# A change to a kernel

A Trainium2 kernel in Tile. Each change is traced through the code before it is run; then its result is given, and at the end why.

## The reference

~~~python
import numpy as np
def setup_inputs():
    return {
        "x": np.random.randn(8192, 8192).astype(np.float32),
        "k": 1,
    }
def reference(x: np.ndarray, k: int) -> np.ndarray:
    return np.rot90(x, k)
import numpy as _np_drawn
_drawn = setup_inputs
def setup_inputs():
    _np_drawn.random.seed(146725708)
    return _drawn()
~~~

## The kernel

This version passes the check below.

~~~python
import copy
import concourse.bass as bass
import concourse.tile as tile
from concourse import mybir
P = 128
R = 1024
T = R // P
W = 4096
G = 4
J = W // (G * P)
CH = G * P
F = G * R
SLOTS = T * J - 1
END = T // 2
H = 2
LAND = 2
OUTS = 3
LINE = 1024
HEAD = 224
def whole_reads(nc):
    for fn in nc.m.functions:
        for block in fn.blocks:
            for n, ins in enumerate(block.instructions):
                if not isinstance(ins, mybir.InstDMACopy):
                    continue
                src = ins.ins[0]
                ap = [list(d) for d in src.ap]
                if len(ap) == 3 and ap[2][0] == 1 and ap[1][0] == ap[2][1]:
                    ap = [ap[0], [1, 1], [1, ap[1][1] * ap[2][1]]]
                    block.instructions[n] = copy.replace(
                        ins,
                        ins=[copy.replace(src, ap=ap)],
                        ant_dge_precooked=False,
                    )
def slot(kk, t, j):
    at = t * J + j if kk % 2 == 0 else J + t + j * T
    return (at + kk // 2 * (J + 1)) % SLOTS
def kernel_body(tc: tile.TileContext, x: bass.AP, k: bass.AP, out: bass.AP):
    nc = tc.nc
    assert k == 1, f"only k=1 supported, got {k}"
    nc.at_finalize(whole_reads)
    N, M = x.shape
    dt = x.dtype
    macros = [(r0, c0) for r0 in range(0, N, R) for c0 in range(0, M, W)]
    KK = len(macros)
    n_out = KK * J
    n_load = KK * T
    assert T == J
    outs = [(kk, range(T), [j]) for kk in range(KK - 1) for j in range(J)]
    wide = T // END
    for t in range(0, T, END):
        for j in range(0, J, wide):
            outs.append((KK - 1, range(t, t + END), range(j, j + wide)))
    assert len(outs) == n_out
    order = [(kk, a, b) for kk in range(KK) for a in range(T) for b in range(J)]
    for i, (kk, t, j) in enumerate(order):
        if i >= SLOTS:
            pk, pj, pt = order[i - SLOTS]
            assert slot(kk, t, j) == slot(pk, pt, pj)
    with tc.tile_critical():
        head = nc.alloc_sbuf_tensor("head", [P, HEAD], dt)
        ident, scratch = head[:, :P], head[:, P : P + 1]
        bufs = [nc.alloc_sbuf_tensor(f"buf{i}", [P, F], dt) for i in range(LAND + OUTS)]
        ring = nc.alloc_sbuf_tensor("ring", [P, SLOTS * CH], dt)
        for b in bufs:
            assert nc.lookup_mloc(b).addr % LINE == 0
        ps = [
            nc.alloc_psum_tensor(f"ps{h}", [P, F // H], mybir.dt.float32)
            for h in range(H)
        ]
        s_id = nc.alloc_semaphore("s_id")
        s_land = [nc.alloc_semaphore(f"s_land{i}") for i in range(LAND + OUTS)]
        s_store = [nc.alloc_semaphore(f"s_store{i}") for i in range(LAND + OUTS)]
        s_rev = nc.alloc_semaphore("s_rev")
        s_first = nc.alloc_semaphore("s_first")
        s_half = nc.alloc_semaphore("s_half")
        s_ev = nc.alloc_semaphore("s_ev")
        def load_buf(m):
            if m < T:
                return m % (LAND + OUTS)
            return LAND + 2 if m == T else (m - T - 1) % LAND
        def out_buf(n):
            e = n - (n_out - J)
            if e < 0:
                return LAND + (n + 1) % OUTS
            ends = [load_buf(n_load - 2)]
            ends += [LAND + (n_out - J + i + 1) % OUTS for i in range(OUTS)]
            ends += [load_buf(n_load - 1)]
            return ends[e % len(ends)]
        pieces, rev = {}, {}
        done = 0
        for m in range(n_load):
            kk, t = divmod(m, T)
            got = []
            if m >= T:
                full = (s_half, H * (m - T + 1))
                first = (s_first, m - T + 2)
            else:
                full = None
                first = (s_first, 1) if t == T - 1 else None
            begin = wide if kk == KK - 1 else 1
            cuts = [0, begin, J - 1, J] if t == T - 1 else [0, J - 1, J]
            if m < T - 1:
                cuts = [0, J]
            for lo, hi in zip(cuts[:-1], cuts[1:]):
                got.append((lo, hi, first if hi == J else full if lo == 0 else None))
                done += 1
                for j in range(lo, hi):
                    rev[m, j] = done
            pieces[m] = got
        def runs(kk, t, lo, hi):
            at = [slot(kk, t, j) for j in range(lo, hi)]
            i = 0
            while i < len(at):
                n = 1
                step = at[i + 1] - at[i] if i + 1 < len(at) else 1
                if step > 0:
                    while i + n < len(at) and at[i + n] - at[i + n - 1] == step:
                        n += 1
                else:
                    step = 1
                yield lo + i, n, at[i], step
                i += n
        def load(e, m):
            r0, c0 = macros[m // T]
            b = load_buf(m)
            e.dma_start(
                out=bufs[b][:], in_=x[r0 + m % T * P : r0 + (m % T + 1) * P, c0 : c0 + W]
            ).then_inc(s_land[b], 16)
        def uses_before(n_or_m, buf):
            return sum(buf(i) == buf(n_or_m) for i in range(n_or_m))
        for m in range(LAND + OUTS):
            load(nc.sync, m)
        with nc.Block() as block:
            @block.gpsimd
            def _(e):
                e.memset(ident, 0.0).then_inc(s_id, 1)
                e.wait_ge(s_id, 1)
                e.affine_select(
                    out=ident,
                    in_=ident,
                    compare_op=mybir.AluOpType.not_equal,
                    fill=1.0,
                    base=0,
                    pattern=[[-1, P]],
                    channel_multiplier=1,
                ).then_inc(s_id, 1)
            @block.sync
            def _(e):
                for m in range(LAND + OUTS, n_load):
                    last = [i for i in range(m) if load_buf(i) == load_buf(m)]
                    e.wait_ge(s_rev, rev[last[-1], J - 1])
                    load(e, m)
                for b in range(LAND + OUTS):
                    n = sum(out_buf(i) == b for i in range(n_out))
                    if n:
                        e.wait_ge(s_store[b], 16 * n)
            @block.vector
            def _(e):
                for m in range(n_load):
                    kk, t = divmod(m, T)
                    b = load_buf(m)
                    a = bufs[b][:].rearrange("p (j c) -> p j c", c=CH)
                    e.wait_ge(s_land[b], 16 * (uses_before(m, load_buf) + 1))
                    for lo, hi, wait in pieces[m]:
                        if wait:
                            e.wait_ge(*wait)
                        for j, n, at, step in runs(kk, t, lo, hi):
                            v = ring[:, at * CH : (at + (n - 1) * step + 1) * CH]
                            i = e.tensor_copy(
                                out=bass.AP(
                                    tensor=v.tensor,
                                    offset=v.offset,
                                    ap=[v.ap[0], [step * CH, n], [1, CH]],
                                ),
                                in_=a[:, j : j + n, ::-1],
                            )
                        i.then_inc(s_rev, 1)
            @block.tensor
            def _(e):
                seen = {}
                def wait(sem, n):
                    if seen.get(sem, 0) < n:
                        seen[sem] = n
                        e.wait_ge(sem, n)
                e.wait_ge(s_id, 2)
                for n, (kk, ts, js) in enumerate(outs):
                    blocks = [(j, g) for j in reversed(js) for g in range(G)]
                    half = len(blocks) // H
                    rows = len(ts) * P
                    def transpose(t, b):
                        j, g = blocks[b]
                        if n:
                            wait(s_ev, H * (n - 1) + b // half + 1)
                        wait(s_rev, rev[kk * T + t, j])
                        at = slot(kk, t, j) * CH + g * P
                        f = b % half * rows + (t - ts[0]) * P
                        i = e.transpose(
                            ps[b // half][:, f : f + P], ring[:, at : at + P], ident
                        )
                        if t == ts[-1] and b % half == half - 1:
                            i.then_inc(s_half, 1)
                        elif t == ts[0] and b == len(blocks) - 1:
                            i.then_inc(s_first, 1)
                    order = [(t, b) for b in range(len(blocks)) for t in ts]
                    if js[0] == 0:
                        order.sort()
                    for t, b in order:
                        transpose(t, b)
            @block.scalar
            def _(e):
                e.wait_ge(s_id, 2)
                e.copy(scratch, ident[:, :1])
                for n, (kk, ts, js) in enumerate(outs):
                    r0, c0 = macros[kk]
                    rows = len(ts) * P
                    b = out_buf(n)
                    for h in range(H):
                        if h == 0:
                            stores = uses_before(n, out_buf)
                            loads = [i for i in range(n_load) if load_buf(i) == b]
                            if stores:
                                e.wait_ge(s_store[b], 16 * stores)
                            elif loads:
                                e.wait_ge(s_rev, rev[loads[-1], J - 1])
                        e.wait_ge(s_half, H * n + h + 1)
                        e.copy(
                            bufs[b][:, h * F // H : (h + 1) * F // H], ps[h][:]
                        ).then_inc(s_ev, 1)
                    top = M - c0 - (js[-1] + 1) * CH
                    e.wait_ge(s_ev, H * (n + 1))
                    e.dma_start(
                        out=out[
                            top : top + len(js) * CH, r0 + ts[0] * P : r0 + ts[0] * P + rows
                        ].rearrange("(g m) f -> m g f", m=P),
                        in_=bufs[b][:].rearrange("m (g f) -> m g f", f=rows),
                    ).then_inc(s_store[b], 16)
_INS = ['x', 'k']
_OUTS = [((8192, 8192), 'float32')]
_NUMBERS = {'k': 1}
def kernel(**inputs):
    import numpy as _np
    import concourse.bacc as _bacc
    import concourse.tile as _tile
    from concourse import mybir as _mybir
    from concourse.bass_utils import run_bass_kernel_spmd as _run
    nc = _bacc.Bacc("TRN2", target_bir_lowering=False, num_devices=1)
    arrays, args = {}, []
    for name in _INS:
        if name in _NUMBERS:
            args.append(_NUMBERS[name])
            continue
        a = _np.ascontiguousarray(inputs[name])
        if a.dtype.kind in "iu":
            a = a.astype(_np.int64)
        arrays[f"in_{name}_dram"] = a
        args.append(nc.dram_tensor(f"in_{name}_dram", a.shape, _mybir.dt.from_np(a.dtype), kind="ExternalInput").ap())
    for i, (shape, dtype) in enumerate(_OUTS):
        dt = _mybir.dt.from_np(_np.dtype(dtype))
        args.append(nc.dram_tensor(f"out_{i}_dram", shape, dt, kind="ExternalOutput").ap())
    with _tile.TileContext(nc) as tc:
        kernel_body(tc, *args)
    r = _run(nc, [arrays], core_ids=[0])
    got = tuple(r.results[0][f"out_{i}_dram"] for i in range(len(_OUTS)))
    return got[0]
~~~

## The check

Each version is built for the chip and then run in the instruction-level simulator with its race detector on. The run must end, and the outputs must be finite and agree with the reference within bounds. A version can fail by a data race, a semaphore race, a deadlock, NaN or inf, wrong values, a read of memory that it has not written, or a refusal by the build. The simulator fills memory that was never written with NaN and refuses most reads of bytes that still belong to an earlier tile. Tile gives a tile its slot at its first write; tiles of one tag take their slots in the order in which the code first writes them, while other ready work may be reordered; a deadlock over slots is found when the kernel is built. The race detector takes semaphore waits and drains, with what follows from them, as order. Queue order serves between TensorE's matmuls and transposes, except in the row-tile case below; on another engine it does not order a compute instruction's write after an earlier compute instruction's read, whatever the distance. It also counts as data races, when nothing orders them, two engines on one PSUM bank and 32-partition quadrant, reads included; two matmuls from different row tiles of one tiling mode into one bank and quadrant; and two Pool instructions in which different Q7 cores both read or both write the same 16 partitions, the cores being counted from each operand's start partition. A wait on an engine's compute instruction covers its earlier compute instructions. Most reads of SBUF or PSUM bytes last written under another tensor's name are refused, padding included.

## Change 1, to the kernel above

~~~diff
--- before.py
+++ after.py
@@ -15,6 +15,8 @@
 H = 2
 LAND = 2
 OUTS = 3
+FEW = 16
+LEFT = 4
 LINE = 1024
 HEAD = 224
 def whole_reads(nc):
@@ -52,6 +54,19 @@
         for j in range(0, J, wide):
             outs.append((KK - 1, range(t, t + END), range(j, j + wide)))
     assert len(outs) == n_out
+    n_few = n_out - J + 2
+    kk, ts, js = outs[n_few]
+    assert len(js) == 2 and END * P * H * G == F
+    blocks = [(j, g * P, P) for j in reversed(js) for g in range(G)]
+    few = [[(js[-1], g * P // 2 + h * FEW, P // 2) for g in range(G)] for h in range(H)]
+    outs[n_few] = (kk, ts, js, few)
+    outs.insert(n_few + 1, (kk, ts, js, [blocks[2 : 2 + G], blocks[2 + G :]]))
+    n_out += 1
+    def halves(n):
+        if len(outs[n]) == 4:
+            return outs[n][3]
+        blocks = [(j, g * P, P) for j in reversed(outs[n][2]) for g in range(G)]
+        return [blocks[: len(blocks) // H], blocks[len(blocks) // H :]]
     order = [(kk, a, b) for kk in range(KK) for a in range(T) for b in range(J)]
     for i, (kk, t, j) in enumerate(order):
         if i >= SLOTS:
@@ -75,16 +90,17 @@
         s_first = nc.alloc_semaphore("s_first")
         s_half = nc.alloc_semaphore("s_half")
         s_ev = nc.alloc_semaphore("s_ev")
+        s_few = nc.alloc_semaphore("s_few")
         def load_buf(m):
             if m < T:
                 return m % (LAND + OUTS)
             return LAND + 2 if m == T else (m - T - 1) % LAND
         def out_buf(n):
-            e = n - (n_out - J)
+            e = n - (KK * J - J)
             if e < 0:
                 return LAND + (n + 1) % OUTS
             ends = [load_buf(n_load - 2)]
-            ends += [LAND + (n_out - J + i + 1) % OUTS for i in range(OUTS)]
+            ends += [LAND + (KK * J - J + i + 1) % OUTS for i in range(OUTS)]
             ends += [load_buf(n_load - 1)]
             return ends[e % len(ends)]
         pieces, rev = {}, {}
@@ -151,8 +167,29 @@
                     last = [i for i in range(m) if load_buf(i) == load_buf(m)]
                     e.wait_ge(s_rev, rev[last[-1], J - 1])
                     load(e, m)
+                kk, ts, js, _ = outs[n_few]
+                b = out_buf(n_few)
+                top = M - macros[kk][1] - (js[-1] + 1) * CH
+                left = macros[kk][0] + ts[0] * P
+                rows = len(ts) * P
+                for h in range(H):
+                    e.wait_ge(s_ev, H * n_few + h + 1)
+                    for at in (0, 2 * FEW):
+                        for d in range(LEFT):
+                            first = top + h * FEW + at + d
+                            e.dma_start(
+                                out=bass.AP(
+                                    tensor=out.tensor,
+                                    offset=out[first : first + 1, left : left + 1].offset,
+                                    ap=[[LEFT * M, FEW // LEFT], [4 * FEW * M, G], [1, rows]],
+                                ),
+                                in_=bufs[b][
+                                    at + d : at + FEW : LEFT, h * F // H : (h + 1) * F // H
+                                ].rearrange("m (g f) -> m g f", f=rows),
+                            ).then_inc(s_few, 16)
+                e.wait_ge(s_few, 16 * 2 * H * LEFT)
                 for b in range(LAND + OUTS):
-                    n = sum(out_buf(i) == b for i in range(n_out))
+                    n = sum(out_buf(i) == b and i != n_few for i in range(n_out))
                     if n:
                         e.wait_ge(s_store[b], 16 * n)
             @block.vector
@@ -184,35 +221,37 @@
                         seen[sem] = n
                         e.wait_ge(sem, n)
                 e.wait_ge(s_id, 2)
-                for n, (kk, ts, js) in enumerate(outs):
-                    blocks = [(j, g) for j in reversed(js) for g in range(G)]
-                    half = len(blocks) // H
+                for n, (kk, ts, js, *_) in enumerate(outs):
+                    parts = halves(n)
                     rows = len(ts) * P
-                    def transpose(t, b):
-                        j, g = blocks[b]
+                    def transpose(t, h, b):
+                        j, off, width = parts[h][b]
                         if n:
-                            wait(s_ev, H * (n - 1) + b // half + 1)
+                            wait(s_ev, H * (n - 1) + h + 1)
                         wait(s_rev, rev[kk * T + t, j])
-                        at = slot(kk, t, j) * CH + g * P
-                        f = b % half * rows + (t - ts[0]) * P
+                        at = slot(kk, t, j) * CH + off
+                        f = b * rows + (t - ts[0]) * P
                         i = e.transpose(
-                            ps[b // half][:, f : f + P], ring[:, at : at + P], ident
+                            ps[h][:width, f : f + P], ring[:, at : at + width], ident
                         )
-                        if t == ts[-1] and b % half == half - 1:
+                        if t == ts[-1] and b == len(parts[h]) - 1:
                             i.then_inc(s_half, 1)
-                        elif t == ts[0] and b == len(blocks) - 1:
+                        elif t == ts[0] and h == H - 1 and b == len(parts[h]) - 1:
                             i.then_inc(s_first, 1)
-                    order = [(t, b) for b in range(len(blocks)) for t in ts]
+                    order = [
+                        (t, h, b) for h in range(H) for b in range(len(parts[h])) for t in ts
+                    ]
                     if js[0] == 0:
                         order.sort()
-                    for t, b in order:
-                        transpose(t, b)
+                    for t, h, b in order:
+                        transpose(t, h, b)
             @block.scalar
             def _(e):
                 e.wait_ge(s_id, 2)
                 e.copy(scratch, ident[:, :1])
-                for n, (kk, ts, js) in enumerate(outs):
+                for n, (kk, ts, js, *_) in enumerate(outs):
                     r0, c0 = macros[kk]
+                    parts = halves(n)
                     rows = len(ts) * P
                     b = out_buf(n)
                     for h in range(H):
@@ -224,16 +263,22 @@
                             elif loads:
                                 e.wait_ge(s_rev, rev[loads[-1], J - 1])
                         e.wait_ge(s_half, H * n + h + 1)
+                        width = parts[h][0][2]
+                        f = len(parts[h]) * rows
                         e.copy(
-                            bufs[b][:, h * F // H : (h + 1) * F // H], ps[h][:]
+                            bufs[b][:width, h * F // H : h * F // H + f], ps[h][:width, :f]
                         ).then_inc(s_ev, 1)
-                    top = M - c0 - (js[-1] + 1) * CH
+                    if n == n_few:
+                        continue
+                    groups = sum(len(part) for part in parts)
+                    top = M - c0 - js[0] * CH - groups * P
+                    left = r0 + ts[0] * P
                     e.wait_ge(s_ev, H * (n + 1))
                     e.dma_start(
-                        out=out[
-                            top : top + len(js) * CH, r0 + ts[0] * P : r0 + ts[0] * P + rows
-                        ].rearrange("(g m) f -> m g f", m=P),
-                        in_=bufs[b][:].rearrange("m (g f) -> m g f", f=rows),
+                        out=out[top : top + groups * P, left : left + rows].rearrange(
+                            "(g m) f -> m g f", m=P
+                        ),
+                        in_=bufs[b][:, : groups * rows].rearrange("m (g f) -> m g f", f=rows),
                     ).then_inc(s_store[b], 16)
 _INS = ['x', 'k']
 _OUTS = [((8192, 8192), 'float32')]
~~~

### Trace

1. Hunks in order.
   - Constants `FEW = 16`, `LEFT = 4`.
   - `outs[n_few]` becomes a 4-tuple with its own parts, a new entry is inserted after it, `n_out` grows by 1, and `halves` is added.
   - `s_few` is allocated; `out_buf` uses `KK * J - J` in place of `n_out - J`.
   - The sync queue gains 16 small stores from the few buffer, waits on `s_ev` and `s_few`, and leaves `n_few` out of the closing `s_store` counts.
   - The PE loop indexes parts by (h, b) with a width.
   - The scalar loop copies a width and length per part, skips the store for `n_few`, and computes `top` from `groups`.

2. Numbers. T = J = 8, KK = 16, n_load = 128, SLOTS = 63, F = 4096. Originally there are 128 outs: 120 single-j ones, then eight of macro 15 with END = 4 and wide = 2. So n_few = 122, with ts = 0..3 and js = (4, 5). The assertion holds: 4·128·2·4 = 4096. The inserted entry is 123, the old 123..127 become 124..128, and n_out = 129.

3. Do the few parts cover the right rows? Part h holds (5, 64g + 16h, 64). Ring column q of chunk 5 belongs in output row top + q, since `a[:, j : j + n, ::-1]` reverses each chunk and top = M − c0 − 6·512. PSUM partition m of group g in half h is q = 64g + 16h + m. The stores take m in 0..15 and 32..47. For h = 0 that gives offsets 0..15 and 32..47 in each 64; h = 1 gives 16..31 and 48..63. Together they cover q = 0..255 once. The furthest column read is 192 + 16 + 64 = 272, inside 512.

4. Small store shapes. The source slice `at + d : at + FEW : LEFT` is 4 partitions with step 4, by 4 groups of 512. The destination is `[[LEFT * M, 4], [4 * FEW * M, 4], [1, 512]]`, first row top + 16h + at + d. Partition at + d + 4i goes to row first + 4i, and group g adds 64g. That agrees with step 3. Partition movement is in dim 0 only, as the Trainium skill's DMA page requires. `whole_reads` merges the source's last two dims to 2048 elements per partition, so the counts stay equal.

5. Entry 123. Its parts are blocks[2:6] and blocks[6:8], lengths 4 and 2. The scalar writes columns 0..2047 and 2048..3071, and the store reads `groups * rows` = 6·512 = 3072. top = M − c0 − 2048 − 768, which is the full pair's start plus 256. This is correct. For ordinary entries the new `top` equals the old one (4 or 8 groups).

6. PE. `ps[h][:width, f : f + P]` with width 64 takes a [128, 64] ring slice against the 128×128 identity, giving [64, 128]. f reaches 3·512 + 3·128 + 128 = 2048, the size of `ps[h]`. The scalar reads only `[:width, :f]`, so no unwritten PSUM partitions are read. Each out still gives two `s_half` increments and one `s_first`. Vector's largest waits are s_half 240 (outs 0..119) and s_first 121 (out 120), both before the inserted entry. The PE wait on `s_ev`, H(n−1)+h+1, matches two scalar increments per entry; for n = 123 it is 245 and 246.

7. `out_buf` at the tail. load_buf(126) = 117 % 2 = 1 and load_buf(127) = 0. The middle entries are 2 + 121%3 = 3, 2 + 122%3 = 4, 2 + 123%3 = 2. So ends = [1, 3, 4, 2, 0].
   - n = 120..124: buffers 1, 3, 4, 2, 0.
   - n = 125..128: buffers 1, 3, 4, 2.
   Thus n = 122 (few) and n = 127 both use buffer 4.

8. Does the reuse of buffer 4 still have a reachable wait? The unchanged scalar lines are `stores = uses_before(n, out_buf)` and `e.wait_ge(s_store[b], 16 * stores)`, where `uses_before` counts every i in range(n) with the same buffer and has no exception for `n_few`.
   - Early outs on buffer 4: (n+1) % 3 = 2, so n = 1, 4, …, 118, which is 40 outs.
   - At n = 122: stores = 40, wait 640, met by those 40 stores.
   - At n = 127: stores = 40 + 1 = 41, wait `s_store[4]` ≥ 656.

9. Who increments `s_store[4]`? Only the scalar's own store, `.then_inc(s_store[b], 16)`. For n = 122 the line `if n == n_few: continue` skips it, and sync's replacement stores increment `s_few` instead. Before n = 127 issues its own store, the total is 40·16 = 640. The next increment to 656 is n = 127's own store, later on the same queue behind the wait. Entry 128 uses buffer 2 and also lies behind it. The wait can never be met.

10. What follows. Scalar stops at n = 127, h = 0. Its PSUM evacuations stop, so PE can fill for 127 but blocks at 128 on s_ev. Sync gets through `s_few`: 2 halves × 2 ranges × 4 = 16 stores, 256, equal to `16 * 2 * H * LEFT`. It then waits in the closing loop; for buffer 4 it wants 40 + 1 = 41 stores, 656, which also never comes.

11. Is something met earlier? Sync reads buffer 4 after s_ev 245 and 246, the scalar copies it stores. Overwriting that buffer would be n = 127's act, which is blocked. The other reuses count properly: n = 125 on buffer 1 waits for 120's store, and n = 126 on buffer 3 counts 121 and the early ones, all incrementing `s_store[3]`. No second increment mixes into an `s_store` wait. The few operands are legal: PE reads SBUF and writes fp32 PSUM, ScalarE reads PSUM from partition 0, and the DMAs touch SBUF and DRAM only. SBUF allocations do not grow.

12. Weighing. The geometry and the new stores are sound. The one fault is the count at n = 127: it asks for 656 while at most 640 can arrive, on every schedule. The forecast is a hang, found when the run stops with scalar, PE and sync waiting.

Verdict before the run: it deadlocks (chance of passing: 3 in 100).

### Result

The version deadlocked.

~~~text
DeadlockException: Deadlock detected!
simulate(): machine quiescent with 40 timeline(s) still parked — deadlock:
  core 0 I-341: parked on SemWait { wait: SyncWait { sync_type: semaphore, id: 108, ant_name: Some("s_store2"), wait_mode: sem_ge_imm, wait_value: Some(672), wait_reg: None }, receive_overhead_ns: 0 }
  core 0 I-5532: parked on SemWait { wait: SyncWait { sync_type: semaphore, id: 114, ant_name: Some("s_ev"), wait_mode: sem_ge_imm, wait_value: Some(255), wait_reg: None }, receive_overhead_ns: 29 }
~~~

## Trying a fix

Steps 8 and 9 found it. `s_ev` 255 is PE at entry 128; `s_store2` 672 is sync's closing count, missing entry 128's store. The two lines omit scalar's likely `s_store[4]` 656. The repair must drop `n_few` from that count and await its `s_few` stores.

~~~diff
--- before.py
+++ after.py
@@ -257,5 +257,7 @@
                     for h in range(H):
                         if h == 0:
-                            stores = uses_before(n, out_buf)
+                            stores = sum(out_buf(i) == b and i != n_few for i in range(n))
+                            if n > n_few and b == out_buf(n_few):
+                                e.wait_ge(s_few, 16 * 2 * H * LEFT)
                             loads = [i for i in range(n_load) if load_buf(i) == b]
                             if stores:
~~~

Entry 127 now asks `s_store[4]` for 640, which its 40 earlier stores supply, and `s_few` for 256, the full total of the 16 small stores, so no copy overwrites bytes they still read. Those stores need only `s_ev` 246, so no cycle arises. The closing counts stay reachable: 656 on buffer 4 and 672 on buffer 2. The remaining risk is a fault in the last two entries, which never ran to the end, or wrong values in the small stores; the geometry recounts correctly. Chance of passing: 93 in 100.

The patched version passed the check.

The run confirms that entry 127's wait is now reachable and that entries 127 and 128 finish with correct values; the patched version was not run on a chip. It cures the fault and keeps the small stores on sync. The `s_store` wait of 640 repeats entry 122's. "Those stores need only `s_ev` 246" is false: they also stand behind sync's `s_rev` waits. Scalar's 656 follows from the code; the message's line for it is left out of the print, so the print alone does not show it.

## Why change 1 failed

A wait for at least a count opens only if increments that do not themselves depend on it, on its own queue or through another, can reach that count. That rule is the code's arithmetic. Before the change every entry's store raised `s_store[b]`, so `uses_before` counted uses and stores alike. On a chip the wait is equally unsatisfiable, which the Trainium skill's page on debugging hangs lists as a cause of hangs; not run.

The trace in hindsight. Steps 8 and 9 decided it. The sums for buffers, columns, rows and semaphores recount correctly. Step 10 has the right count but is misleading on where sync stops: "It then waits in the closing loop; for buffer 4 it wants 40 + 1 = 41 stores". The loop takes buffers 0 and 1 first, which complete, and parks at buffer 2, so buffer 4's wait is never reached. Its claim that PE blocks at 128 on `s_ev` is confirmed by the message. The patched version, unchanged elsewhere, settles for the simulator the small stores and the 64-wide transposes.

To carry over. When a store moves to another queue and another semaphore, recount every wait that derives its target from the number of earlier uses of that buffer, including later reuse waits on the original queue and not just the closing one. A later write to the buffer must also be ordered after the moved store's reads, here by the wait on `s_few`.
